# Attention score buffers: five buffers with one shared zero margin, and the distance products issued earlier as one operation

A Trainium2 kernel in Tile, reviewed for correctness before it was run.

## The reference

~~~python
import math
import jax, jax.numpy as jnp
from jax import lax
import numpy as np
D_MODEL = 1024
BATCH = 1
SEQ = 1024
DEPTH = 2
N_MIXERS = 2
CONV_WIDTH = 3
HEAD_DIM = 64
N_Q_HEADS = D_MODEL // HEAD_DIM
N_KV_HEADS = 4
GROUP = N_Q_HEADS // N_KV_HEADS
WINDOW = 128
BLOCK = 128
D_FF = ((8 * D_MODEL // 3 + 255) // 256) * 256
QKV_WIDTH = (N_Q_HEADS + 2 * N_KV_HEADS) * HEAD_DIM
N_CONV_LAYERS = (DEPTH + 1) // 2
N_ATTN_LAYERS = DEPTH // 2
EPS = 1e-6
kernel_name = "hybrid_shortconv_swa_sink_alibi_swiglu"
def rmsnorm(x, gain):
    xf = x.astype(jnp.float32)
    r = lax.rsqrt(jnp.mean(xf * xf, axis=-1, keepdims=True) + EPS)
    return (xf * r).astype(x.dtype) * gain
def alibi_slopes():
    h = jnp.arange(1, N_Q_HEADS + 1, dtype=jnp.float32)
    return jnp.exp2(-8.0 * h / N_Q_HEADS)
def short_conv_mixer(h, w_in, conv_w, w_out):
    d = h.shape[-1]
    bcx = h @ w_in
    b_gate, c_gate, xv = jnp.split(bcx, 3, axis=-1)
    u = b_gate * xv
    y = lax.conv_general_dilated(
        u, conv_w[:, None, :].astype(u.dtype),
        window_strides=(1,), padding=[(CONV_WIDTH - 1, 0)],
        dimension_numbers=('NWC', 'WIO', 'NWC'), feature_group_count=d)
    return (c_gate * y) @ w_out
def swa_sink_attention(h, w_qkv, q_gain, k_gain, sinks, w_o):
    bsz, s, _ = h.shape
    nb = s // BLOCK
    qkv = h @ w_qkv
    q_end = N_Q_HEADS * HEAD_DIM
    k_end = q_end + N_KV_HEADS * HEAD_DIM
    q = qkv[..., :q_end].reshape(bsz, s, N_KV_HEADS, GROUP, HEAD_DIM)
    k = qkv[..., q_end:k_end].reshape(bsz, s, N_KV_HEADS, HEAD_DIM)
    v = qkv[..., k_end:].reshape(bsz, s, N_KV_HEADS, HEAD_DIM)
    q = rmsnorm(q, q_gain)
    k = rmsnorm(k, k_gain)
    qb = q.reshape(bsz, nb, BLOCK, N_KV_HEADS, GROUP, HEAD_DIM)
    def band(t):
        tp = jnp.pad(t, ((0, 0), (BLOCK, 0), (0, 0), (0, 0)))
        tb = tp.reshape(bsz, nb + 1, BLOCK, N_KV_HEADS, HEAD_DIM)
        return jnp.concatenate([tb[:, :-1], tb[:, 1:]], axis=2)
    kw = band(k)
    vw = band(v)
    scale = 1.0 / math.sqrt(HEAD_DIM)
    scores = jnp.einsum('bnqkgd,bnskd->bnkgqs', qb, kw).astype(jnp.float32) * scale
    qi = jnp.arange(BLOCK)[:, None]
    kj = jnp.arange(2 * BLOCK)[None, :]
    dist = qi + BLOCK - kj
    key_pos = (jnp.arange(nb) * BLOCK - BLOCK)[:, None, None] + kj[None]
    mask = (dist >= 0)[None] & (dist < WINDOW)[None] & (key_pos >= 0)
    slopes = alibi_slopes().reshape(N_KV_HEADS, GROUP)
    alibi = -slopes[:, :, None, None] * dist.astype(jnp.float32)[None, None]
    scores = scores + alibi[None, None]
    scores = jnp.where(mask[None, :, None, None], scores, -jnp.inf)
    sink = sinks.astype(jnp.float32).reshape(N_KV_HEADS, GROUP)
    sink_col = jnp.broadcast_to(sink[None, None, :, :, None, None],
                                scores.shape[:-1] + (1,))
    logits = jnp.concatenate([scores, sink_col], axis=-1)
    p = jax.nn.softmax(logits, axis=-1)[..., :-1]
    out = jnp.einsum('bnkgqs,bnskd->bnqkgd', p.astype(vw.dtype), vw)
    out = out.reshape(bsz, s, N_Q_HEADS * HEAD_DIM)
    return out @ w_o
def swiglu_ffn(h, w_gate_up, w_down):
    gu = h @ w_gate_up
    g, u = jnp.split(gu, 2, axis=-1)
    return (jax.nn.silu(g) * u) @ w_down
def setup_inputs(seed: int = 0) -> dict:
    key = jax.random.key(seed)
    ks = jax.random.split(key, 14)
    f32 = jnp.float32
    d = D_MODEL
    def w(k, shape, fan_in):
        return jax.random.normal(k, shape, f32) * (fan_in ** -0.5)
    return {
        "x": jax.random.normal(ks[0], (BATCH, SEQ, d), f32),
        "conv_w_in": w(ks[1], (N_CONV_LAYERS, d, 3 * d), d),
        "conv_w": w(ks[2], (N_CONV_LAYERS, CONV_WIDTH, d), CONV_WIDTH),
        "conv_w_out": w(ks[3], (N_CONV_LAYERS, d, d), d),
        "attn_w_qkv": w(ks[4], (N_ATTN_LAYERS, d, QKV_WIDTH), d),
        "attn_q_gain": 1.0 + 0.05 * jax.random.normal(ks[5], (N_ATTN_LAYERS, HEAD_DIM), f32),
        "attn_k_gain": 1.0 + 0.05 * jax.random.normal(ks[6], (N_ATTN_LAYERS, HEAD_DIM), f32),
        "attn_sinks": 0.5 * jax.random.normal(ks[7], (N_ATTN_LAYERS, N_Q_HEADS), f32),
        "attn_w_o": w(ks[8], (N_ATTN_LAYERS, N_Q_HEADS * HEAD_DIM, d), N_Q_HEADS * HEAD_DIM),
        "norm_mixer": 1.0 + 0.05 * jax.random.normal(ks[9], (DEPTH, d), f32),
        "norm_ffn": 1.0 + 0.05 * jax.random.normal(ks[10], (DEPTH, d), f32),
        "ffn_w_gate_up": w(ks[11], (DEPTH, d, 2 * D_FF), d),
        "ffn_w_down": w(ks[12], (DEPTH, D_FF, d), D_FF),
    }
def reference(x, conv_w_in, conv_w, conv_w_out, attn_w_qkv, attn_q_gain, attn_k_gain,
              attn_sinks, attn_w_o, norm_mixer, norm_ffn, ffn_w_gate_up, ffn_w_down):
    for i in range(DEPTH):
        h = rmsnorm(x, norm_mixer[i])
        j = i // N_MIXERS
        if i % N_MIXERS == 0:
            mix = short_conv_mixer(h, conv_w_in[j], conv_w[j], conv_w_out[j])
        else:
            mix = swa_sink_attention(h, attn_w_qkv[j], attn_q_gain[j], attn_k_gain[j],
                                     attn_sinks[j], attn_w_o[j])
        x = x + mix
        h = rmsnorm(x, norm_ffn[i])
        x = x + swiglu_ffn(h, ffn_w_gate_up[i], ffn_w_down[i])
    return x
_drawn_inputs = setup_inputs
def setup_inputs(seed=0):
    import zlib
    import numpy as np
    out = dict(_drawn_inputs(seed))
    spreads = {}
    factors = {'attn_q_gain': 6.288, 'attn_k_gain': 6.275, 'attn_sinks': 200.0}
    for name, (base, spread) in spreads.items():
        noise = np.random.default_rng([zlib.crc32(name.encode()), seed]).standard_normal(out[name].shape)
        drawn = base * np.exp(spread * noise) if base else spread * noise
        out[name] = __import__('jax').numpy.asarray(drawn.astype(out[name].dtype))
    for name, factor in factors.items():
        out[name] = (out[name] * factor).astype(out[name].dtype)
    return out
~~~

## The kernel before

This version passed the check below.

Parts that the change does not touch are left out, as marked.

~~~python
import heapq
from collections import deque
from contextlib import ExitStack
from types import SimpleNamespace
import concourse.bass as bass
import concourse.tile as tile
from concourse import mybir
from concourse._compat import with_exitstack
F32 = mybir.dt.float32
F32R = mybir.dt.float32r
AF = mybir.ActivationFunctionType
ALU = mybir.AluOpType
P = 128
D = 1024
T = 1024
NK = D // P
NB = T // P
HD = 64
NH = 16
DFF = 2816
NF = DFF // P
NCONV = 3
EPS = 1e-6
MASKED = -1e30
NKV = 4
TILES = [0, 2, 1, 3, 4, 6, 5, 7]
HEADS = [2 * i + e for i in TILES for e in range(2)]
SLOPES = [2.0 ** (-8.0 * (h + 1) / NH) for h in HEADS]
C_GAIN = 0
C_CONV = C_GAIN + 4 * NK
C_SINK = C_CONV + NCONV * NK
C_QG = C_SINK + NK
C_KG = C_QG + 1
C_NEGS = C_KG + 1
C_ONES = C_NEGS + NK
C_HALF = C_ONES + 1
C_ID = C_HALF + 2
C_DIST = C_ID + P
SUB = P // 2
KEYS = 3 * SUB
C_END = C_DIST + KEYS
LAG = 4
QUERY_ORDER = (0, 5, 2, 6, 1, 3, 4)
KEY_ORDER = (0, 1, 5, 2, 6, 3, 4)
KEYS_AS_PAIR = 4
STREAMED = (5, 2, 3, 4)
ORDER = "SPTMEDkAPHLVOPK"
EARLY = 4
REST = 2
WARM = 9
KINDS = 7
SUMS = {2: 3, 3: 0, 5: 2, 6: 1}
GROUP = 4
HALF = T // 2
RING = 8
PAIRS = NF // 2
SLOTS = (PAIRS + 1) // 2
MM = 0.2265
LEAD = 13.0
@with_exitstack
def trunk_kernel(ctx: ExitStack, tc: tile.TileContext, xT, small, w_in, w_out, w_q, w_v, w_o, w_gu, w_dn, out):
    nc = tc.nc
    sb = ctx.enter_context(tc.tile_pool(name="sb", bufs=1))
    pm = ctx.enter_context(tc.tile_pool(name="pm", bufs=1, space=bass.MemoryType.PSUM))
    dve, act, pool, pe = nc.vector, nc.scalar, nc.gpsimd, nc.tensor
    uid = [0]
    def slot(tag, shape=(P, D), dtype=F32, bufs=1):
        uid[0] += 1
        return sb.tile(list(shape), dtype, tag=tag, name=f"{tag}_{uid[0]}", bufs=bufs)
    def pair_slot(tag):
        return slot(tag, (P, 2, D), F32R)
    def bank(tag):
        uid[0] += 1
        return pm.tile([P, 512], F32, tag=tag, name=f"{tag}_{uid[0]}", bufs=4 if tag == "acc" else 1)
# ... lines 75 to 111 left out
    SPARE = ("P0", "P1")
    class Acc:
        def __init__(self, tags=("acc", "acc")):
            self.parts = [(bank(tags[h]), slice(h * 512, h * 512 + 512)) for h in (0, 1)]
        def half(self, h):
            return self.parts[h][0]
    def product_step(ps, w, xs, k, first, last):
        wh = w.hi[:, k * P : (k + 1) * P]
        wl = w.lo[:, k * P : (k + 1) * P]
        for j in (0, 1):
            for h in (0, 1):
                c = slice(h * 512, h * 512 + 512)
                pe.matmul(ps.half(h), wh, xs[:, j, c], start=first and j == 0, stop=False)
            yield
        for h in (0, 1):
            c = slice(h * 512, h * 512 + 512)
            pe.matmul(ps.half(h), wl, xs[:, 0, c], start=False, stop=last)
        yield
    def product(ps, w, operands, n=None):
        n = n or len(operands)
        for k in range(n):
            yield from product_step(ps, w, operands[k], k, k == 0, k == n - 1)
# ... lines 134 to 136 left out
    def times(out_t, ps, in1):
        for src, c in ps.parts:
            dve.tensor_tensor(out_t[:, c], src, in1[:, c], ALU.mult)
    cst = slot("cst", (P, C_END))
# ... lines 141 to 145 left out
    for tag in [f"G{k}" for k in range(12)]:
        slot(tag)
    for tag in ("s0", "s1"):
        slot(tag, (P, HALF))
    X = [slot(f"X{k}") for k in range(NK)]
    ident = cst[:, C_ID : C_ID + P]
    ones = cst[:, C_ONES : C_ONES + 1]
    half = cst[:, C_HALF : C_HALF + 2]
    dist = cst[:, C_DIST : C_DIST + KEYS]
    state = {}
    def finish_x(stage, m, first, hi_eng=act, ss_eng=pool, parts=1):
        g = cst[:, C_GAIN + stage * NK + m : C_GAIN + stage * NK + m + 1]
        if first:
            state["xs"] = {}
        xs = pair_slot(f"XS{m}")
        state["xs"][m] = xs
        cs = [slice(i * D // parts, (i + 1) * D // parts) for i in range(parts)]
        for c in cs:
            if hi_eng is act:
# ... lines 165 to 172 left out
        else:
            sq = slot(("G2", "G11")[m % 2])
            act.activation(sq, X[m], AF.Square)
            ss_eng.tensor_tensor(state["ss"], state["ss"], sq, ALU.add)
# ... lines 177 to 193 left out
    def token_mean(h, m):
        ps = bank("P3")
        ss = state["ss", h]
        for b in range(4):
            pe.matmul(ps[:, b : b + 1], ss[:, b * P : (b + 1) * P], ones, start=True, stop=True)
        dve.tensor_scalar(m, ps[:, 0:4], 1.0 / D, EPS, ALU.mult, ALU.add)
    def token_r_rows():
        ss = state["ss"]
        one = slot("s0", (P, P), F32R)
        dve.memset(plain(one), 1.0)
        hi, lo = slot("G3", dtype=F32R), slot("G4", dtype=F32R)
# ... lines 205 to 227 left out
    def issue_behind(op, other, reason):
        info = mybir.DependencyInfo(mybir.DependencyClass.NoSync, mybir.DependencyReason.DATA)
        tc.add_manual_dep(op.ins, other.ins.name, info, reason=reason)
    def conv_layer(follow):
# ... lines 232 to 390 left out
        Y = {}
# ... lines 392 to 538 left out
        R = {}
# ... lines 540 to 573 left out
        C_OF = {0: (0, 0), 1: (0, 0), 2: (0, 1), 3: (1, 1), 4: (1, 0), 5: (1, 1), 6: (0, 1)}
# ... lines 575 to 718 left out
    def pure_sums_of(a11, a12, a21, a22, s2, s3, s1, s4):
# ... lines 720 to 724 left out
        ]
    def added_sums(dst, parts, line, t, gap):
        def copy(i):
            if isinstance(parts[i], list):
# ... lines 729 to 847 left out
    def operands_of(line, slots):
        B = {k: [] for k in range(KINDS)}
# ... lines 850 to 861 left out
    def channel_mixer(layer, next_stage, src_of, operands, raw_tags, extra_tags, keep_tags, slots, begin_with=(), first_w=None, line=None, lead_in=None, before=None, follow=None):
# ... lines 863 to 1083 left out
        H = {}
# ... lines 1085 to 1216 left out
        HB = {k: {} for k in range(KINDS)}
# ... lines 1218 to 1346 left out
        E = mybir.EngineType
# ... lines 1348 to 1351 left out
    def attention_layer():
# ... lines 1353 to 1363 left out
        def head_stats(st, sq, b0, n):
            for b in range(n):
                o = 2 * (b0 + b)
                pe.matmul(st[:, o : o + 2], sq[:, b * P : (b + 1) * P], half, start=True, stop=True)
        def head_mean(st):
            m = slot("hr_m", (P, NB, 2), bufs=2)
            dve.scalar_tensor_tensor(
                m,
                st[:, 0 : 2 * NB].rearrange("p (b h) -> p b h", h=2),
                1.0 / HD,
                it["eps"].unsqueeze(2).to_broadcast([P, NB, 2]),
                ALU.mult,
                ALU.add,
# ... lines 1377 to 1390 left out
        def query_mean(st):
            m = slot("hr_m", (P, NB, 2), bufs=2)
            src = st[:, 0 : 2 * NB].rearrange("p (b h) -> p b h", h=2)
            for e in range(2):
                to = slice(e * SUB, (e + 1) * SUB)
                for sub in range(2):
                    of = slice(sub * SUB, (sub + 1) * SUB)
                    dve.scalar_tensor_tensor(m[to, :, sub], src[of, :, e], 1.0 / HD, it["eps_q"][to, :, sub], ALU.mult, ALU.add)
            return m
        def query_newton(i, y, t, m):
            dve.scalar_tensor_tensor(t, t, 0.5, m, ALU.mult, ALU.mult)
            dve.scalar_tensor_tensor(y, t, 1.5, y, ALU.subtract, ALU.mult)
            minus[i] = y
            away[i] = slot("away", (P, NB, 2), bufs=3)
            dve.scalar_tensor_tensor(away[i], m, cst[:, C_NEGS + i : C_NEGS + i + 1], y, ALU.mult, ALU.mult)
        minus = {}
        away = {}
        it = {}
        v = []
        summed = {}
        workspace = []
        def operand_sums(p, tags, t):
# ... lines 1413 to 1416 left out
            def first():
                if len(tags) == 2:
                    s["tiles"] = [slot(tag, (P, 2, 2, HALF), F32R) for tag in tags]
                    s["t"] = [a[:, i] for a in s["tiles"] for i in (0, 1)]
# ... lines 1421 to 1423 left out
                if not workspace:
                    rooms_ = [slot(tag) for tag in ("G7", "G4")]
                    workspace.extend(a[:, h] for a in rooms_ for h in (lo_half, hi_half))
                s["raw"] = [workspace[i] for i in (1, 2, 3, 0)]
                s["b12"] = workspace[0]
                act.activation(s["b12"], X[even][:, hi_half], AF.Copy, scale=ge)
            def sum_(i):
                raw = s["raw"]
                of, g, less = (
                    (X[even][:, lo_half], ge, s["b12"]),
                    (X[odd][:, hi_half], mo, raw[0]),
                    (X[odd][:, hi_half], go, s["b12"]),
                    (X[odd][:, lo_half], mo, raw[1]),
                )[i]
                dve.scalar_tensor_tensor(raw[i], of, g, less, ALU.mult, ALU.subtract)
# ... lines 1439 to 1448 left out
            for n, i in enumerate((0, 2, 1, 3)):
                at(t + 0.7 + 0.7 * n, sum_, i)
                at(t + 1.45 + 0.7 * n, hi, i)
                at(t + 3.5 + 0.7 * n, lo, i)
            for i in (0, 1) if len(tags) == 2 else range(4):
                at(t + 6.4, store if len(tags) == 2 else store_one, i)
        def project_v(q):
            ps = []
            for i in range(4):
                if i % 2 == 0:
                    pb = bank("acc")
                ps.append(pb[:, (i % 2) * 256 : (i % 2) * 256 + 256])
                t = slice((4 * q + i) * P, (4 * q + i + 1) * P)
                for k in range(NK):
                    wh, wl = it["wv"][k // 4]
                    c = slice((k % 4) * 256, (k % 4) * 256 + 256)
                    pe.matmul(ps[i], xs[k][:, 0, t], wh[:, c], start=k == 0, stop=False)
                    pe.matmul(ps[i], xs[k][:, 0, t], wl[:, c], start=False, stop=False)
                    pe.matmul(ps[i], xs[k][:, 1, t], wh[:, c], start=False, stop=k == NK - 1)
            return ps
        def keep_v(q, pair):
            if pair == 0:
                v.append(slot(f"A{4 + q}", (P, 4, NKV, 2, HD), F32R))
            two = []
            for i in (2 * pair, 2 * pair + 1):
                src = it["v", q][i].rearrange("p (g d) -> p g d", d=HD)
                rb = it["r"][:, 4 * q + i : 4 * q + i + 1]
                two.append((v[q][:, i, :, 0, :], v[q][:, i, :, 1, :], src, rb))
            for hi, lo, src, rb in two:
                act.activation(hi, src, AF.Copy, scale=rb)
            for hi, lo, src, rb in two:
                dve.scalar_tensor_tensor(lo, src, rb, plain(hi), ALU.mult, ALU.subtract)
        kz = {}
        def spread(eng, wide, y):
            copy = act.copy if eng is act else eng.tensor_copy
            copy(wide.rearrange("p (b h d) -> p b h d", b=4, h=2), y.unsqueeze(3).to_broadcast([P, 4, 2, HD]))
        def turn_blocks(pb, wide):
            for b in range(4):
                t = slice(b * P, (b + 1) * P)
                pe.transpose(pb[:, t], wide[:, t], ident)
        s_bufs = []
        def clear_margins(s):
            pool.memset(s[:, 0, KEYS:], 0.0)
            pool.memset(s[:, 1, 0:SUB], 0.0)
        def another_buffer():
            s_bufs[3] = slot("XS0", (P, 2, D))[:, 0, lo_half].rearrange("p (e c) -> p e c", e=2)
            clear_margins(s_bufs[3])
        def last_x_back():
            X[NK - 1] = slot(f"X{NK - 1}")
            nc.sync.dma_start(X[NK - 1], x_aside)
        def score_buffers():
            g2 = slot("G2")
            s_bufs.append(slot("s0", (P, 2, 2 * P)))
            s_bufs.extend(g2[:, h * 512 : h * 512 + 512].rearrange("p (e c) -> p e c", e=2) for h in (0, 1))
            s_bufs.append(slot(f"X{NK - 1}")[:, lo_half].rearrange("p (e c) -> p e c", e=2))
            for s in s_bufs:
                clear_margins(s)
        def keys_and_values():
            def load(name, src, n, t):
                def f():
                    it[name] = Weights()
                    nc.sync.dma_start(it[name].raw.rearrange("p (k c) -> p k c", k=n), src)
                at(t, f)
            def split_v(q):
                raw = it["wv", q].raw
                hi, lo = (slot(f"G{8 + 2 * i + q}", dtype=F32R) for i in (0, 1))
                dve.tensor_copy(hi, raw)
                dve.tensor_tensor(lo, raw, plain(hi), ALU.subtract)
                it.setdefault("wv", []).append((hi, lo))
            t = begin
            at(t - 150.0, act.preload_act_table_set, "natural_log_exp_and_others")
            at(t - 20.0, constants)
            at(t + 9.0, lambda: nc.sync.dma_start(x_aside, X[NK - 1]))
            for q in (0, 1):
                load(("wv", q), w_v[:, 4 * q : 4 * q + 4, :], 4, t + (-14.0, -12.5)[q])
                at(t + (-9.3, -6.6)[q], split_v, q)
            operand_sums(0, ("A2", "A3"), t - 4.6)
            operand_sums(1, ("A0", "A1"), t + 1.5)
            operand_sums(2, ("A4", "A5"), t + 8.0)
            def mean():
                ps = bank("P3")
                for b in range(NB):
                    c = slice(b % 4 * P, (b % 4 + 1) * P)
                    pe.matmul(ps[:, b : b + 1], state["ss", b // 4][:, c], ones, start=True, stop=True)
                it["ps"] = ps
            def token_rows():
# ... lines 1535 to 1539 left out
                for e in range(2):
                    for sub in range(2):
                        of = it["eps"][sub * SUB : (sub + 1) * SUB, :]
                        dve.tensor_copy(it["eps_q"][e * SUB : (e + 1) * SUB, :, sub], of)
                rsqrt(it["r"], m, (P, NB))
            def part(g, e, i):
# ... lines 1546 to 1554 left out
                elif i == 2:
                    eng = dve if (g, e) == (0, 0) else pool
                    eng.tensor_tensor(lo[rows, e, :], raw[rows, :], plain(hi[rows, e, :]), ALU.subtract)
                else:
# ... lines 1559 to 1570 left out
        Q = {}
        O = {}
        sums = {}
        least = {}
        S = {}
        PT = {}
        PV = {}
        key_raw = {}
        halves_of = (lo_half, hi_half)
        seq = [(KEYS_AS_PAIR, k) for k in KEY_ORDER] + [(u, k) for u in range(NK // 2) for k in QUERY_ORDER]
        n_first = 2 * KINDS
# ... lines 1582 to 1584 left out
        def pair_rooms():
# ... lines 1586 to 1591 left out
            rooms["raws"] = [x[:, i] for x in (wr, g0) for i in (0, 1)]
            rooms["grans"] = wl + [rooms["spare"], slot("G2", (P, 2, 4 * P), F32R)]
            rooms["banks"] = [bank(f"P{i}") for i in range(3)]
        def raw_room(j):
# ... lines 1596 to 1598 left out
        def load_granule(j):
            if j < len(seq):
                u, k = seq[j]
                src = {0: w_q[0, u][:, 0], 1: w_q[0, u][:, 1], 4: w_q[1, u][:, 1]}
                src = src[k] if k in src else q_sums[SUMS[k], u][:, 0 : 4 * P]
                nc.sync.dma_start(raw_room(j), src)
            elif j == len(seq):
                nc.sync.dma_start(raw_room(j).rearrange("p (k c) -> p k c", c=P), w_o[0][:, 0 : len(early), :])
        def split_granule(j, hi_eng=dve, lo_eng=pool):
            g, raw = gran_room(j), raw_room(j)
            act.copy(g[:, 0], raw) if hi_eng is act else hi_eng.tensor_copy(g[:, 0], raw)
# ... lines 1610 to 1620 left out
        def raw_of_odd(u):
# ... lines 1622 to 1627 left out
            if not last_raw:
                both = slot("XS7", (P, 2, D))
                last_raw[0] = both[:, 0], both[:, 1]
            return last_raw[0]
        def finish(u, k, soon):
# ... lines 1633 to 1661 left out
        def first_pairs():
# ... lines 1663 to 1742 left out
            for j in range(n_first + 2):
                if j < n_first:
                    t = begins[j - 3 + (j == n_first - 1)] + 0.05 if j > 3 else begin + 14.0 + 2.4 * j
                    at(t, split_granule, j, act, pool if j > 10 else dve)
                if j < 6:
                    at(begin + (2.0 + 1.2 * j if j < 4 else 5.5 + 2.4 * j), load_granule, j)
                else:
                    at(begins[j - (6 if j < n_first else 4)] + (0.02 if j <= n_first else 1.0), load_granule, j)
            at(begins[n_first - 1] + 0.05, split_granule, n_first, act, dve)
            at(begins[n_first - 1] + 1.0, split_granule, n_first + 1, act, pool)
            at(begins[n_first - 1] + 1.2, load_granule, n_first + 2)
            for n in range(4):
                at(begins[4] + 3.0 * n, load_operand, n)
            at(begins[11] + 0.1, load_operand, 4)
            at(begins[13] + 0.1, score_buffers)
            pos["free"] = "P3"
            t = line.end
            at(t - 1.6, first.hi0)
# ... lines 1761 to 1765 left out
            for d, f in ((0.5, first.hi2), (1, first.hi3), (1.5, first.lo2), (3, first.lo3)):
                agenda.setdefault(d, []).append(f)
        def keep_q(i, raw_of, side=None, later=0, hold=0, steps=False):
            t = {}
# ... lines 1770 to 1775 left out
            def stats_of(b0=0, n=NB):
                if "st" not in t:
                    t["st"] = bank(pos["free"])
                for b in range(b0, b0 + n, 2):
                    head_stats(t["st"], t["side"][b // 4][:, b % 4 * P : (b % 4 + 2) * P], b, 2)
# ... lines 1781 to 1790 left out
            def raw_half(h, rows):
                return t["raw"][rows, h * 512 : h * 512 + 512].rearrange("p (s q) -> p s q", q=SUB)
            def part_hi(h, e):
                rows, _ = halves(e)
                if e == 0:
                    Q.setdefault(i, []).append(slot(f"G{(3, 5)[h] + i % 2}", (P, 8, 2, SUB), F32R))
                act.copy(Q[i][h][rows, :, e, :], raw_half(h, rows))
            def part_lo(h, e, eng=pool):
                rows, rest = halves(e)
                q = Q[i][h]
# ... lines 1801 to 1817 left out
                )
            for d, f in ((1, lambda: squares(0)), (1.5, lambda: squares(1)), (2.5, stats_of), (2.5, mean), (3, guess), (3, newton)):
                plan(d + later, f)
            for n, (h, e) in enumerate(((0, 0), (0, 1), (1, 0), (1, 1))):
                d = later + hold + 2 + n + 0.5 * (n > 0)
                plan(d, lambda h=h, e=e: part_hi(h, e))
                plan(d + (0.5 if n else 1), lambda h=h, e=e: part_lo(h, e))
        def key_blocks(b):
            return [1] if b == 0 else [0, 1]
        def sub_keys(b, sub):
            s = 2 * b + sub
            k0 = max(s - 2, 0) * SUB
            return k0, (s + 1) * SUB - k0
        def scores(i, b):
            hi, lo = kz[i // 4]
            g = i % 2
            ps = bank("P0").rearrange("p (e c) -> p e c", e=2)
            for sub in (0, 1):
                k0, n = sub_keys(b, sub)
                kc = slice(k0, k0 + n)
                q = Q[i][b // 4][:, (2 * b + sub) % 8].rearrange("p e q -> p (e q)")
                pe.matmul(ps[:, sub, 0:n], q, hi[:, g, kc], start=True, stop=False)
                pe.matmul(ps[:, sub, 0:n], q, lo[:, g, kc], start=False, stop=True)
            S[i, b] = {"ps": ps}
        def distances(i, b):
            s = s_bufs[(i * NB + b) % 4]
            for sub in (0, 1):
                _, n = sub_keys(b, sub)
                end = (3 + sub) * SUB
                pool.tensor_scalar(s[:, sub, end - n : end], dist[:, KEYS - n :], away[i][:, b, sub : sub + 1], None, ALU.mult)
        def maxima(i, b):
            u = S[i, b]
            s = s_bufs[(i * NB + b) % 4]
            if i % 2 == 0 and b % 4 == 0:
                least[i // 2, b // 4] = slot("mx", (P, 8, 2), bufs=2)
            u["s"], u["live"], u["mx"] = s, [], []
            for sub in (0, 1):
                _, n = sub_keys(b, sub)
                end = (3 + sub) * SUB
                live = s[:, sub, end - n : end]
                mx = least[i // 2, b // 4][:, (2 * b + sub) % 8, i % 2 : i % 2 + 1]
                dve.tensor_tensor_reduce(
                    live,
                    u["ps"][:, sub, 0:n],
                    live,
                    minus[i][:, b, sub : sub + 1],
                    sinks[:, i : i + 1],
                    ALU.add,
                    ALU.min,
                    mx,
                )
                u["live"].append(live)
                u["mx"].append(mx)
        def exponents(i, b):
            u = S[i, b]
            if i % 2 == 0 and b % 4 == 0:
                sums[i // 2, b // 4] = slot("den", (P, 8, 2), bufs=3)
            for sub in (0, 1):
                live = u["live"][sub]
                den = sums[i // 2, b // 4][:, (2 * b + sub) % 8, i % 2 : i % 2 + 1]
                act.activation(live, live, AF.Exp, bias=u["mx"][sub], scale=-1.0, accum_out=den)
        def turn(i, b):
            s = S.pop((i, b))["s"]
            own, pos["free"] = ("P1", "P3") if b % 2 else ("P3", "P1")
            ps = bank(own).rearrange("p (k e c) -> p k e c", k=2, e=2)
            for kb in key_blocks(b):
                for e in range(2):
                    pe.transpose(ps[:, kb, e, :], s[:, e, kb * P : (kb + 1) * P], ident)
            PT[i, b] = ps
        def turn_hi(i, b):
            ps = PT[i, b]
            both = slot(f"G{b % 2}", (P, 2, 2, 2, P), F32R)
            f = key_blocks(b)[0]
            act.copy(both[:, 0, f:], ps[:, f:])
            PT[i, b] = (ps, both)
        def turn_lo(i, b):
            ps, both = PT[i, b]
            f = key_blocks(b)[0]
            dve.tensor_tensor(both[:, 1, f:], ps[:, f:], plain(both[:, 0, f:]), ALU.subtract)
        def values(i, b):
            both = PT.pop((i, b))[1]
            th, tl = both[:, 0], both[:, 1]
            kbs = key_blocks(b)
            g = 2 * (i // 4) + i % 2
            ps = pos["values"] if b % 2 and pos["values"] else bank("P2")
            ps = ps[:, 0 : 2 * P].rearrange("p (e c) -> p e c", e=2)
            for n, kb in enumerate(kbs):
                blk = b - 1 + kb
                first, last = n == 0, n == len(kbs) - 1
                vb = v[blk // 4][:, blk % 4, g].rearrange("p l d -> p (l d)")
                pe.matmul(ps, vb, th[:, kb], start=first, stop=False)
                pe.matmul(ps, vb, tl[:, kb], start=False, stop=last)
            p = i // 2
            if b == 0 and i % 2 == 0:
# ... lines 1912 to 1914 left out
                else:
                    both = slot(("A2", "XS6")[p - 2], (P, 2, 2, HALF))
                    O[p, 0], O[p, 1] = both[:, 0], both[:, 1]
            PV[i, b] = ps
        def keep_o(i, b):
            ps = PV.pop((i, b))
            rows = slice((i % 2) * HD, (i % 2 + 1) * HD)
            o = O[i // 2, b // 4][rows, :, (b % 4) * P : (b % 4 + 1) * P].rearrange("p e (s q) -> p s e q", q=SUB)
            ps = ps.rearrange("p s (e q) -> p s e q", q=SUB)
            act.copy(o, ps[0:HD])
            dve.tensor_tensor(o, ps[HD:P], o, ALU.add)
        def divide_steps(p, h, k):
            it = {}
            def sink():
                t = least[p, h]
                tiles = sinks[:, 2 * p : 2 * p + 2]
                pool.tensor_tensor(t, t, tiles.unsqueeze(1).to_broadcast([P, 8, 2]), ALU.subtract)
                act.activation(t, t, AF.Exp)
                pool.tensor_tensor(sums[p, h], sums[p, h], t, ALU.add)
            def wide():
                d = sums[p, h]
                if k == 0:
                    dve.reciprocal(d, d)
                it["wide"] = slot("s1", (P, HALF))
                spread(pool, it["wide"], d[:, 4 * k : 4 * k + 4, :])
            def rows():
                it["ps"] = bank(pos["free"])
                turn_blocks(it["ps"], it["wide"])
            def scale():
                c = slice(k * 2 * P, (k + 1) * 2 * P)
                o = O[p, h][:, :, c].rearrange("p e (s q) -> p s e q", q=SUB)
                dve.tensor_tensor(o, o, it["ps"].rearrange("p (s e q) -> p s e q", s=4, q=SUB), ALU.mult)
            return wide, rows, scale, sink
        due = {}
        divisions = {}
        for p in range(NK // 2):
            for h in (0, 1):
                for k in (0, 1):
                    *steps, sink = divide_steps(p, h, k)
                    divisions[p, h, k] = wide, rows, scale = steps
                    n = 16 * p + 16 + 6 * h + 2 * k
                    if k == 0:
                        due.setdefault(n - 4, []).append(sink)
                    due.setdefault(n - 2, []).append(wide)
                    due.setdefault(n, []).extend([rows, scale])
        for n in due:
            due[n].sort(key=lambda f: f.__name__ == "wide")
        units = [(i, b) for i in range(NK) for b in range(NB)]
        NU = len(units)
        pos = {"n": -LAG, "step": 0, "free": "P1", "piece": 0, "values": None}
        agenda = {}
        def plan(d, f):
            agenda.setdefault(pos["step"] + d, []).append(f)
        def planned_early():
            for f in agenda.pop(pos["step"] - 0.5, []):
                f()
        def planned():
            for f in agenda.pop(pos["step"], []):
                f()
            pos["step"] += 1
        def step(work, full=True):
            n = pos["n"]
            pos["n"] += full
            at = lambda d, f: f(*units[n - d]) if full and 0 <= n - d < NU else None
            pos["piece"] = 0
            def piece():
                next(work, None)
                pos["piece"] += 1
            calls = {
                "S": lambda: at(0, scores),
                "T": lambda: at(2, turn),
                "V": lambda: at(3, values),
                "O": lambda: at(3, keep_o),
                "M": lambda: at(0, maxima),
                "A": lambda: at(-1, distances),
                "E": lambda: at(1, exponents),
                "D": lambda: [f() for f in due.pop(n, [])] if full else None,
                "H": lambda: at(2, turn_hi),
                "L": lambda: at(2, turn_lo),
                "P": piece,
                "k": planned_early,
                "K": planned,
            }
            for c in ORDER:
                calls[c]()
        o_split = {}
        def split_o(i, tag, d):
            o_split[i] = pair_slot(tag)
            for h in (0, 1):
                hi, lo = split_o_half(i, h, pool)
                plan(d + h, hi)
                plan(d + h + 0.5, lo)
        def split_o_half(i, h, lo_eng):
            hi, lo = (o_split[i][:, j, h * HALF : h * HALF + HALF] for j in (0, 1))
            raw = lambda: O[i // 2, h][:, i % 2, :]
            return (
                lambda: act.copy(hi, raw()),
                lambda: lo_eng.tensor_tensor(lo, raw(), plain(hi), ALU.subtract),
            )
        early = list(range(EARLY))
        late = list(range(EARLY, NK))
        def soon(f):
            plan(-0.5 if pos["piece"] == 0 else 0, f)
        loads = [(k, p) for u, k in seq[n_first:] if k in STREAMED for p in range(NK // 2)]
        first_rooms = {}
        used = {"n": 0}
        def room(n):
# ... lines 2022 to 2025 left out
            r = n if n < 4 else (n - 8) % 5
            return xs[2 * r][:, :, hi_half] if r < 4 else rooms["spare"]
        def load_operand(n):
            if n < len(loads):
                k, p = loads[n]
                src = q_ops[p, STREAMED.index(k)].rearrange("p (j c) -> p j c", c=HALF)
# ... lines 2032 to 2039 left out
        def work_of_pairs():
            n = 0
            for j in range(n_first, len(seq)):
                u, k = seq[j]
                plan(0, lambda j=j: split_granule(j + 1, dve, pool) if j > n_first else None)
                if j > n_first:
                    load_granule(j + 2)
# ... lines 2047 to 2060 left out
                            if k == 4:
                                raw, side = raw_of_odd(u)
                                keep_q(2 * u + 1, lambda raw=raw: raw, side, later=3 if u + 1 < NK // 2 else 2)
                        if n % 7 in (2, 4, 5, 0):
                            yield
        keys_and_values()
        yield
        E = mybir.EngineType
        with tc.manual_schedule(engines={E.PE, E.Activation, E.DVE, E.Pool, E.SP}):
            rooms["banks"] = [bank("acc") for _ in range(4)]
            pos["values"] = rooms["banks"][3]
            for n in (5, 6, 7):
                load_operand(n)
            for d, g, e in ((2, 0, 1), (5.5, 1, 0), (7, 1, 1)):
                for i, dd in enumerate((0, 0, 1.5 if g == 0 else 1, 4.5 if g == 0 else 3)):
                    plan(d + dd, lambda g=g, e=e, i=i: it["part"](g, e, i))
            keep_q(1, lambda: rooms["odd"], later=4, hold=2.5)
            work = work_of_pairs()
            for _ in range(NB * (NK - 2)):
                for i, n in ((0, 36), (1, 39), (2, 41), (3, 43)):
                    if pos["n"] == n:
                        split_o(i, ("A0", "XS1", "XS3", "XS5")[i], 0)
                step(work)
            run(work)
            another_buffer()
            pos["values"] = None
            j = len(seq)
            w = SimpleNamespace(hi=gran_room(j)[:, 0], lo=gran_room(j)[:, 1])
            todo = [late[0], late[1]]
            free = ["XS4", "XS7"]
            first_w = {}
            for m in range(NK):
                acc = Acc()
                work = product(acc, w, o_split, len(early))
                for k in range(len(early)):
                    if m + 1 < NK and k == 0:
                        w_next = Weights()
                        w_next.load(w_o[m + 1][:, 0 : len(early), :], 0, len(early))
                    if m == 2 and k == 0:
                        last_x_back()
                    if todo and pos["n"] >= 2 * NB * (todo[0] // 2 + 1) + 8:
                        split_o(todo.pop(0), free.pop(0), 0)
                    if m == NK - 1 and k == 0:
                        for t, tag in ((NK - 2, "XS0"), (NK - 1, "XS2")):
                            o_split[t] = pair_slot(tag)
                            for i, f in enumerate(split_o_half(t, 0, dve)):
                                plan(0.5 + i, f)
                        both = slot("WR", (P, 2, len(late) * P), bufs=2)
                        for t, tag in enumerate(("WH", "WL")):
                            raw = both[:, t]
                            nc.sync.dma_start(raw.rearrange("p (k c) -> p k c", c=P), w_o[t][:, len(early) :, :])
                            first_w[t] = {"w": slot(tag, (P, 2, len(late) * P), F32R, bufs=2)}
                            for i, f in enumerate(split_steps(first_w[t]["w"][:, 0], first_w[t]["w"][:, 1], raw)):
                                plan(1 + t + 0.5 * i, f)
                    step(work, full=(k != REST or m in (2, 5)) and pos["n"] < NU + 3)
                    if m + 1 < NK and k in (1, 2):
                        w_next.split(2 * (k - 1), 2, act, pool)
                run(work)
                plan(0, lambda m=m, acc=acc: add_x(m, acc))
                w = w_next
            assert pos["n"] == NU + 3 and not todo
            while agenda:
                planned_early()
# ... lines 2124 to 2129 left out
        channel_mixer(
            1,
            None,
            lambda m: w_o[m][:, len(early) :, :],
            [o_split[i] for i in late],
            begin_with=begin_with,
            first_w=first_w,
# ... lines 2137 to 2139 left out
            slots=(
                ("XS1", "XS3"),
                ("XS5", "XS6"),
                ("XS4", "XS7"),
                ("XS0", "XS2"),
                ("A5", "A0"),
                ("A3", "A4"),
# ... lines 2147 to 2163 left out
def _small(inp):
# ... lines 2165 to 2172 left out
    for w in range(NCONV):
        c[:, C_CONV + w * NK : C_CONV + (w + 1) * NK] = cols(inp["conv_w"][0, w])
    c[:, C_SINK : C_SINK + NK] = np.repeat(inp["attn_sinks"][0][HEADS].reshape(NK, 2).T, SUB, axis=0)
    c[:, C_QG] = np.concatenate([inp["attn_q_gain"][0]] * 2)
    c[:, C_KG] = np.concatenate([inp["attn_k_gain"][0]] * 2)
    slopes = np.array(SLOPES, np.float64)
    c[:, C_NEGS : C_NEGS + NK] = np.repeat((-slopes).astype(f).reshape(NK, 2).T, SUB, axis=0)
    c[:, C_ONES] = 1.0
    c[:HD, C_HALF] = 1.0
    c[HD:, C_HALF + 1] = 1.0
    c[:, C_ID : C_ID + P] = np.eye(P, dtype=f)
    d = np.arange(P)[:, None] % SUB + P - np.arange(KEYS)[None, :]
    c[:, C_DIST : C_DIST + KEYS] = np.where((d >= 0) & (d < P), -d.astype(f), f(MASKED))
    return c
def _layout(inp):
# ... lines 2188 to 2205 left out
_NAMES = ["xT", "small", "w_in", "w_out", "w_q", "w_v", "w_o", "w_gu", "w_dn"]
def kernel(**inputs):
# ... lines 2208 to 2212 left out
    args = [
        nc.dram_tensor(f"in_{n}", arrays[n].shape, mybir.dt.from_np(arrays[n].dtype), kind="ExternalInput").ap()
        for n in _NAMES
    ]
    args.append(nc.dram_tensor("out_0", (D, T), F32, kind="ExternalOutput").ap())
# ... lines 2218 to 2222 left out
~~~

## The change

The change lets the Pool engine prepare the ALiBi distance terms two units ahead of the scores, at the head of each step, so that the minimum on the Vector engine need not wait for them. To allow this the ring grows from four to five score buffers by using the second half of the `X7` room, with two late replacements in `XS0` once `X7` is needed again. Each buffer becomes a flat 512-column strip in which one zero margin of 64 columns serves both query halves. The two distance products of a block become one broadcast `tensor_tensor`, except for the first block.

~~~diff
--- before.py
+++ after.py
@@ -43,9 +43,9 @@
 QUERY_ORDER = (0, 5, 2, 6, 1, 3, 4)
 KEY_ORDER = (0, 1, 5, 2, 6, 3, 4)
 KEYS_AS_PAIR = 4
 STREAMED = (5, 2, 3, 4)
-ORDER = "SPTMEDkAPHLVOPK"
+ORDER = "ASPTMEDkPHLVOPK"
 EARLY = 4
 REST = 2
 WARM = 9
 KINDS = 7
@@ -1486,24 +1486,30 @@
             for b in range(4):
                 t = slice(b * P, (b + 1) * P)
                 pe.transpose(pb[:, t], wide[:, t], ident)
         s_bufs = []
-        def clear_margins(s):
-            pool.memset(s[:, 0, KEYS:], 0.0)
-            pool.memset(s[:, 1, 0:SUB], 0.0)
+        late_bufs = {}
+        def clear_margin(s):
+            pool.memset(s[:, KEYS : 2 * P], 0.0)
         def another_buffer():
-            s_bufs[3] = slot("XS0", (P, 2, D))[:, 0, lo_half].rearrange("p (e c) -> p e c", e=2)
-            clear_margins(s_bufs[3])
+            room_ = slot("XS0", (P, 2, D))
+            for i in (0, 1):
+                late_bufs[3 + i] = room_[:, i, lo_half]
+                clear_margin(late_bufs[3 + i])
+        def score_buffer(i, b):
+            n = i * NB + b
+            k = n % len(s_bufs)
+            return late_bufs[k] if n >= pos["late"] and k in late_bufs else s_bufs[k]
         def last_x_back():
             X[NK - 1] = slot(f"X{NK - 1}")
             nc.sync.dma_start(X[NK - 1], x_aside)
         def score_buffers():
-            g2 = slot("G2")
-            s_bufs.append(slot("s0", (P, 2, 2 * P)))
-            s_bufs.extend(g2[:, h * 512 : h * 512 + 512].rearrange("p (e c) -> p e c", e=2) for h in (0, 1))
-            s_bufs.append(slot(f"X{NK - 1}")[:, lo_half].rearrange("p (e c) -> p e c", e=2))
+            s_bufs.append(slot("s0", (P, HALF)))
+            for tag in ("G2", f"X{NK - 1}"):
+                both = slot(tag)
+                s_bufs.extend((both[:, lo_half], both[:, hi_half]))
             for s in s_bufs:
-                clear_margins(s)
+                clear_margin(s)
         def keys_and_values():
             def load(name, src, n, t):
                 def f():
                     it[name] = Weights()
@@ -1838,24 +1844,28 @@
                 q = Q[i][b // 4][:, (2 * b + sub) % 8].rearrange("p e q -> p (e q)")
                 pe.matmul(ps[:, sub, 0:n], q, hi[:, g, kc], start=True, stop=False)
                 pe.matmul(ps[:, sub, 0:n], q, lo[:, g, kc], start=False, stop=True)
             S[i, b] = {"ps": ps}
+        def live_parts(i, b):
+            return score_buffer(i, b).rearrange("p (e c) -> p e c", e=2)[:, :, 0:KEYS]
         def distances(i, b):
-            s = s_bufs[(i * NB + b) % 4]
+            if b == 0:
+                for sub in (0, 1):
+                    _, n = sub_keys(b, sub)
+                    far = away[i][:, b, sub : sub + 1].to_broadcast([P, n])
+                    pool.tensor_tensor(live_parts(i, b)[:, sub, KEYS - n :], dist[:, KEYS - n :], far, ALU.mult)
+                return
+            far = away[i][:, b, :].unsqueeze(2).to_broadcast([P, 2, KEYS])
+            pool.tensor_tensor(live_parts(i, b), dist.unsqueeze(1).to_broadcast([P, 2, KEYS]), far, ALU.mult)
+        def maxima(i, b):
+            u = S[i, b]
+            parts = live_parts(i, b)
+            if i % 2 == 0 and b % 4 == 0:
+                least[i // 2, b // 4] = slot("mx", (P, 8, 2), bufs=2)
+            u["s"], u["live"], u["mx"] = score_buffer(i, b), [], []
             for sub in (0, 1):
                 _, n = sub_keys(b, sub)
-                end = (3 + sub) * SUB
-                pool.tensor_scalar(s[:, sub, end - n : end], dist[:, KEYS - n :], away[i][:, b, sub : sub + 1], None, ALU.mult)
-        def maxima(i, b):
-            u = S[i, b]
-            s = s_bufs[(i * NB + b) % 4]
-            if i % 2 == 0 and b % 4 == 0:
-                least[i // 2, b // 4] = slot("mx", (P, 8, 2), bufs=2)
-            u["s"], u["live"], u["mx"] = s, [], []
-            for sub in (0, 1):
-                _, n = sub_keys(b, sub)
-                end = (3 + sub) * SUB
-                live = s[:, sub, end - n : end]
+                live = parts[:, sub, KEYS - n :]
                 mx = least[i // 2, b // 4][:, (2 * b + sub) % 8, i % 2 : i % 2 + 1]
                 dve.tensor_tensor_reduce(
                     live,
                     u["ps"][:, sub, 0:n],
@@ -1881,9 +1891,10 @@
             own, pos["free"] = ("P1", "P3") if b % 2 else ("P3", "P1")
             ps = bank(own).rearrange("p (k e c) -> p k e c", k=2, e=2)
             for kb in key_blocks(b):
                 for e in range(2):
-                    pe.transpose(ps[:, kb, e, :], s[:, e, kb * P : (kb + 1) * P], ident)
+                    c = e * KEYS + kb * P
+                    pe.transpose(ps[:, kb, e, :], s[:, c : c + P], ident)
             PT[i, b] = ps
         def turn_hi(i, b):
             ps = PT[i, b]
             both = slot(f"G{b % 2}", (P, 2, 2, 2, P), F32R)
@@ -1960,9 +1971,9 @@
         for n in due:
             due[n].sort(key=lambda f: f.__name__ == "wide")
         units = [(i, b) for i in range(NK) for b in range(NB)]
         NU = len(units)
-        pos = {"n": -LAG, "step": 0, "free": "P1", "piece": 0, "values": None}
+        pos = {"late": NU, "n": -LAG, "step": 0, "free": "P1", "piece": 0, "values": None}
         agenda = {}
         def plan(d, f):
             agenda.setdefault(pos["step"] + d, []).append(f)
         def planned_early():
@@ -1985,9 +1996,9 @@
                 "T": lambda: at(2, turn),
                 "V": lambda: at(3, values),
                 "O": lambda: at(3, keep_o),
                 "M": lambda: at(0, maxima),
-                "A": lambda: at(-1, distances),
+                "A": lambda: at(-2, distances),
                 "E": lambda: at(1, exponents),
                 "D": lambda: [f() for f in due.pop(n, [])] if full else None,
                 "H": lambda: at(2, turn_hi),
                 "L": lambda: at(2, turn_lo),
@@ -2081,8 +2092,9 @@
                     if pos["n"] == n:
                         split_o(i, ("A0", "XS1", "XS3", "XS5")[i], 0)
                 step(work)
             run(work)
+            pos["late"] = pos["n"] + 2
             another_buffer()
             pos["values"] = None
             j = len(seq)
             w = SimpleNamespace(hi=gran_room(j)[:, 0], lo=gran_room(j)[:, 1])
~~~

## The check

The check is the build for the chip, then a run in the instruction-level simulator with its race detector on. The run must end, and the outputs must be finite and agree with the reference within bounds. The ways it can end:

A. it passes
B. a data race: two accesses to the same memory (SBUF, PSUM or DRAM) that nothing orders, a PSUM bank conflict among them
C. a semaphore race: a wait that different increments can meet, or an increment or clear that is not ordered with a wait and can change what the wait sees
D. deadlock or hang: instructions wait on each other for ever, whether the build finds the cycle, the simulator stops, or the run times out
E. NaN or inf turns up in an output or on the way
F. wrong values: finite, but they differ from the reference by more than the check allows
G. a read of memory that was never written or still holds another tile's data, or an access out of bounds
H. the build refuses the kernel: no space, an operand or instruction that the hardware rules do not allow, or a check of the builder such as low-precision accumulation
I. the chip stops the program with an error

## The review, before the run

**Layout of a score buffer.** `live_parts` views 512 columns as two groups of 256 and keeps `0:KEYS`, with KEYS = 192. Sub 0 therefore lies in columns 0..191 and sub 1 in 256..447. `clear_margin` zeroes 192..255.

`turn` reads from `c = e * KEYS + kb * P`:
- e=0 reads 0..127 and 128..255: its 192 keys, then zeros.
- e=1 reads 192..319 and 320..447: 64 zeros, then its 192 keys.

These are the same two 256-key windows as before. The Pool product, the in-place minimum and the in-place exponent all stay inside the live columns, so the margin stays zero.

**First block.** For b=0 `sub_keys` gives n=64 and n=128. The writes cover 128..191 and 320..447. Only `kb` 1 is turned, which reads 128..255 and 320..447. Columns 256..319 are not read, so no unwritten byte is touched. For b≥1 both counts are 192, which the single broadcast product assumes.

**Ring of five.** At step n, `A` writes unit n+2, which shares a buffer with unit n-3. That unit's last reader is its `turn`, issued at step n-1. `A` now leads the step, but the reader is still earlier in program order, so the buffer wait points backward. With four buffers and a lead of two this would have failed; with five it holds. Steps that are not full issue none of these unit calls and leave n alone.

**Move out of `X7`.** After 48 full steps n is 44, so `pos["late"]` is 46. The distances of unit 45 were issued at n=43, and the next call is for unit 46. Each unit therefore sees one buffer in both `distances` and `maxima`, and `u["s"]` carries it to `turn`. Units 43 and 44 are the last in `X7`; 44 is turned at n=46, at m=0, k=3. `last_x_back` runs at m=2, after that read. Units 48 and 49 are the first in `XS0`, after its margins are cleared.

**Release of `XS0`.** Unit 63 is index 3 and is turned at n=65. Counting full steps, m=6 covers n=64, 65 and 66, and `o_split` takes `XS0` at m=7. Earlier readers of `xs[0]` end with `run(work)`, before `another_buffer`. The tile is whole in both versions, so its second row aliases nothing new, and the same holds for the upper half of `X7`.

**`away[i]`, the place that deserves the least trust.** It is a dictionary filled by `query_newton`; if it were asked for too early, the build would stop with a missing key. Unit 8i is now needed at the head of step n=8i-2.
- i=1: `later=4` puts newton at step 7, n=3; needed at n=6.
- i=3: the pieces number 48 per u at three per step, so `keep_q` comes at step 15. Newton follows at step 21, n=17; needed at n=22.
- i=7: newton at step 52, n=47; needed at n=54.
- Even i: the call is not shown. The even tile should be complete after the fifth granule, near step 11, which puts newton near n=10 plus its `later`. It is needed at n=14, so a `later` of up to 3 is safe.
- i=0: the visible agenda leaves only `hi2`, `hi3`, `lo2` and `lo3` to the steps, so newton appears to run before them; needed at n=-2.

The three `away` slots suffice: `away[3]` is written at n=17, and `away[0]` is last read at n=5.

**Shapes and engine rules.** `[P,2]` widened to `[P,2,KEYS]` and `dist` widened on its middle dim are plain zero-stride SBUF inputs; `sink` already gives Pool such an operand. GpSimd touches no PSUM here. The fp32 product is the same, only as `tensor_tensor`.

**Safe by reading.** No new tag and no extra space. PSUM banks and matmul flags are unchanged. Tile generates the waits for every buffer touched.

Chances: A 92%, B 1%, C 0.5%, D 2%, E 0.5%, F 1%, G 1%, H 2%, I 0%.
Forecast: A

## The result

The version passed the check. It also gave the right result on a Trainium2 chip.

## An earlier try

An earlier version of this change read memory that it had not written, or went out of bounds:

~~~text
RuntimeError: Attempt to read data for sbuf tensor XS0_1438_10171 (id: 1128) accessed memory that's potentially conflicting with
  - XS0_1101_7501 (line 69, id: 931)
~~~

From that version to this one:

~~~diff
--- before.py
+++ after.py
@@ -1481,25 +1481,30 @@
         kz = {}
         def spread(eng, wide, y):
             copy = act.copy if eng is act else eng.tensor_copy
             copy(wide.rearrange("p (b h d) -> p b h d", b=4, h=2), y.unsqueeze(3).to_broadcast([P, 4, 2, HD]))
         def turn_blocks(pb, wide):
             for b in range(4):
                 t = slice(b * P, (b + 1) * P)
                 pe.transpose(pb[:, t], wide[:, t], ident)
         s_bufs = []
+        late_bufs = {}
         def clear_margin(s):
             pool.memset(s[:, KEYS : 2 * P], 0.0)
         def another_buffer():
             room_ = slot("XS0", (P, 2, D))
             for i in (0, 1):
-                s_bufs[3 + i] = room_[:, i, lo_half]
-                clear_margin(s_bufs[3 + i])
+                late_bufs[3 + i] = room_[:, i, lo_half]
+                clear_margin(late_bufs[3 + i])
+        def score_buffer(i, b):
+            n = i * NB + b
+            k = n % len(s_bufs)
+            return late_bufs[k] if n >= pos["late"] and k in late_bufs else s_bufs[k]
         def last_x_back():
             X[NK - 1] = slot(f"X{NK - 1}")
             nc.sync.dma_start(X[NK - 1], x_aside)
         def score_buffers():
             s_bufs.append(slot("s0", (P, HALF)))
             for tag in ("G2", f"X{NK - 1}"):
                 both = slot(tag)
                 s_bufs.extend((both[:, lo_half], both[:, hi_half]))
             for s in s_bufs:
@@ -1835,35 +1840,34 @@
             ps = bank("P0").rearrange("p (e c) -> p e c", e=2)
             for sub in (0, 1):
                 k0, n = sub_keys(b, sub)
                 kc = slice(k0, k0 + n)
                 q = Q[i][b // 4][:, (2 * b + sub) % 8].rearrange("p e q -> p (e q)")
                 pe.matmul(ps[:, sub, 0:n], q, hi[:, g, kc], start=True, stop=False)
                 pe.matmul(ps[:, sub, 0:n], q, lo[:, g, kc], start=False, stop=True)
             S[i, b] = {"ps": ps}
         def live_parts(i, b):
-            n = i * NB + b
-            return s_bufs[n % len(s_bufs)].rearrange("p (e c) -> p e c", e=2)[:, :, 0:KEYS]
+            return score_buffer(i, b).rearrange("p (e c) -> p e c", e=2)[:, :, 0:KEYS]
         def distances(i, b):
             if b == 0:
                 for sub in (0, 1):
                     _, n = sub_keys(b, sub)
                     far = away[i][:, b, sub : sub + 1].to_broadcast([P, n])
                     pool.tensor_tensor(live_parts(i, b)[:, sub, KEYS - n :], dist[:, KEYS - n :], far, ALU.mult)
                 return
             far = away[i][:, b, :].unsqueeze(2).to_broadcast([P, 2, KEYS])
             pool.tensor_tensor(live_parts(i, b), dist.unsqueeze(1).to_broadcast([P, 2, KEYS]), far, ALU.mult)
         def maxima(i, b):
             u = S[i, b]
             parts = live_parts(i, b)
             if i % 2 == 0 and b % 4 == 0:
                 least[i // 2, b // 4] = slot("mx", (P, 8, 2), bufs=2)
-            u["s"], u["live"], u["mx"] = s_bufs[(i * NB + b) % len(s_bufs)], [], []
+            u["s"], u["live"], u["mx"] = score_buffer(i, b), [], []
             for sub in (0, 1):
                 _, n = sub_keys(b, sub)
                 live = parts[:, sub, KEYS - n :]
                 mx = least[i // 2, b // 4][:, (2 * b + sub) % 8, i % 2 : i % 2 + 1]
                 dve.tensor_tensor_reduce(
                     live,
                     u["ps"][:, sub, 0:n],
                     live,
                     minus[i][:, b, sub : sub + 1],
@@ -1962,19 +1966,19 @@
                     n = 16 * p + 16 + 6 * h + 2 * k
                     if k == 0:
                         due.setdefault(n - 4, []).append(sink)
                     due.setdefault(n - 2, []).append(wide)
                     due.setdefault(n, []).extend([rows, scale])
         for n in due:
             due[n].sort(key=lambda f: f.__name__ == "wide")
         units = [(i, b) for i in range(NK) for b in range(NB)]
         NU = len(units)
-        pos = {"n": -LAG, "step": 0, "free": "P1", "piece": 0, "values": None}
+        pos = {"late": NU, "n": -LAG, "step": 0, "free": "P1", "piece": 0, "values": None}
         agenda = {}
         def plan(d, f):
             agenda.setdefault(pos["step"] + d, []).append(f)
         def planned_early():
             for f in agenda.pop(pos["step"] - 0.5, []):
                 f()
         def planned():
             for f in agenda.pop(pos["step"], []):
                 f()
@@ -2083,18 +2087,19 @@
                     plan(d + dd, lambda g=g, e=e, i=i: it["part"](g, e, i))
             keep_q(1, lambda: rooms["odd"], later=4, hold=2.5)
             work = work_of_pairs()
             for _ in range(NB * (NK - 2)):
                 for i, n in ((0, 36), (1, 39), (2, 41), (3, 43)):
                     if pos["n"] == n:
                         split_o(i, ("A0", "XS1", "XS3", "XS5")[i], 0)
                 step(work)
             run(work)
+            pos["late"] = pos["n"] + 2
             another_buffer()
             pos["values"] = None
             j = len(seq)
             w = SimpleNamespace(hi=gran_room(j)[:, 0], lo=gran_room(j)[:, 1])
             todo = [late[0], late[1]]
             free = ["XS4", "XS7"]
             first_w = {}
             for m in range(NK):
                 acc = Acc()
~~~

## Which parts matter

Each of these was run through the same check:

- the change without its part at lines 47 to 47 (from `ORDER = "SPTMEDkAPHLVOPK"`) of the kernel before: passed the check

## Why

The riskiest place is the move from `X7` to `XS0` in the middle of the run.

`pos["n"]` starts at -4. The first loop makes `NB * (NK - 2)` = 48 full steps, so n is 44 when `another_buffer` is called. `"A": lambda: at(-2, distances)` runs two units ahead, so the distances of units 44 and 45 are already written while their `maxima` are still to come. Modulo five they have indices 4 and 0, and index 4 is one of the two that move.

The earlier try replaced the list entries at once: `s_bufs[3 + i] = room_[:, i, lo_half]`. Unit 44 had put its products in the `X7` half. Its `maxima` at n=44 would then take `s_bufs[4]`, which had become `XS0`, where only the margin was written. That fits the message: a read of one `XS0` tile met bytes still held by an earlier `XS0` tile. In the version before, with four buffers and a lead of one, the pending unit was 44, at index 0, while only index 3 moved. The same swap was harmless there.

This version picks the buffer by unit number:

- `pos["late"] = pos["n"] + 2` gives 46, the first unit whose distances are not yet issued.
- `return late_bufs[k] if n >= pos["late"] and k in late_bufs else s_bufs[k]` therefore answers alike for `distances` and `maxima` of every unit.
- `exponents` and `turn` use what `maxima` stored in `u["live"]` and `u["s"]`.

A threshold of 44 would bring the earlier fault back. A threshold of 45 would still hold, because unit 45 has index 0 (both not run).

The old room is free in time. Unit 44 is turned at n=46, in m=0. `last_x_back` comes at m=2, k=0, before the step with n=50. In the other direction, unit 63 is turned at n=65, in m=6, and `XS0` is taken again at m=7.

In the ring, step n writes unit n+2 over unit n-3. That unit was turned at step n-1, so its reader comes earlier in program order, and Tile makes the new write wait for it. With four buffers and `A` at the head, unit n+2 would overwrite unit n-2 before its own `turn` in the same step, and the weights would be wrong (not run). The run with the old `ORDER` passed, so the early place of `A` is not needed for correctness. That also follows from the count, since unit n-3 is already turned wherever `A` stands in step n.

The shared margin keeps the old key windows. The live columns are 0..191 and 256..447, with zeros in 192..255. `c = e * KEYS + kb * P` reads 0..255 for e=0 and 192..447 for e=1. A stride of 256 for e would shift the second half by one margin and read columns 448..511, which nothing in this code writes (not run).

For b=0 only 128..191 and 320..447 are live, and only `kb` 1 is turned. Columns 256..319, which this block does not write, are not read, and neither are 0..127 and 448..511; columns 192..255 are read for e=0 as the zero margin.

The evidence does not show when `away[i]` is made for even i, since the call for even query tiles is left out. The pass shows that the entries exist and hold the right values when read, but not by what margin. The earlier try is this version without `late_bufs` and the threshold; no run removed the fifth buffer or the new margin by itself.

## On a chip

The version also gave the right result on a Trainium2 chip, so correctness is not left to the simulator alone. Nothing shown gives its speed. The Trainium skill's GPSIMD page says that a Pool operation with two inputs shares one read port and is slower per element than one with a single input, so whether the merged `tensor_tensor` with its longer lead pays is open.

## The review in hindsight

The forecast was right. The step that decided it was the count at the move out of `X7`: n is 44, `pos["late"]` is 46, unit 45's distances were issued at n=43, and "Each unit therefore sees one buffer in both `distances` and `maxima`". That is exactly what the earlier try lacked for unit 44. The review followed units 43 and 44 on to `last_x_back` and unit 63 to the next taking of `XS0`, so the end of each room's use was closed by numbers.

The ring argument was also sound. It placed the `turn` of unit n-3 at step n-1 and did not lean on where `A` stands in the step, which agrees with the run under the old `ORDER`.

The least certain point was `away[i]` for even i. The review said that the call was not shown and gave a bound on `later` without claiming a proof, which was the honest limit of the text. The pass settles it for this version.

## What to carry to other kernels

When a producer is moved further ahead of its consumer, list the units in flight at every point where a buffer table is changed. Check that every unit in flight still reaches the buffer its producer wrote: that it does not look the replaced entry up again, that its handle is stored with the unit as `u["s"]` is, or that the choice goes by unit number so that producer and consumer agree. Check separately that the old room is not taken again before its last reader. A swap that was safe at one lead and ring size can fail at another, because both the set of pending units and their indices change.
